# A change to a kernel

A Trainium2 kernel in raw Bass. Each change is traced through the code before it is run; then its result is given, and at the end why.

## The inputs

From the reference program:

~~~python
D_MODEL = 1024
BATCH = 1
SEQ = 512
DEPTH = 2
N_MIXERS = 2
EPS = 1e-6
POOL_WINDOWS = (2, 4, 8, 16)
N_POOL_GROUPS = len(POOL_WINDOWS)
POOL_GROUP_DIM = D_MODEL // N_POOL_GROUPS
HEAD_DIM = 64
N_HEADS = D_MODEL // HEAD_DIM
D_ATTN = N_HEADS * HEAD_DIM
ATTN_PATTERNS = ((128, 1), (512, 4), (2048, 16))
N_ATTN_GROUPS = len(ATTN_PATTERNS)
HEAD_GROUPS = tuple(N_HEADS // N_ATTN_GROUPS + (1 if g < N_HEADS % N_ATTN_GROUPS else 0) for g in range(N_ATTN_GROUPS))
ROPE_THETA = 10000.0
D_FF = -(-8 * D_MODEL // (3 * 256)) * 256
N_POOL_LAYERS = (DEPTH + 1) // 2
N_ATTN_LAYERS = DEPTH // 2
NEG_INF = -1e30
MIX_WIDTH = D_MODEL
SGU_CHUNK = 128
SGU_WIDTH = MIX_WIDTH // 2
SGU_GROUPS = 4
SGU_GROUP_DIM = SGU_WIDTH // SGU_GROUPS
ATT_WIDTH = MIX_WIDTH - SGU_WIDTH
ATT_HEAD_DIM = 64
ATT_HEADS = ATT_WIDTH // ATT_HEAD_DIM
IDX_HEADS = 4
IDX_HEAD_DIM = 64
TOPK_MAX = 256
ROPE_THETA_2 = 500000.0
ROPE_FRACTION = 4
D_FF_2 = 2816
Q_BLOCK = 128
RMS_EPS = 1e-6
def setup_inputs(seed=0):
    out = dict(first_inputs(seed))
    for name, value in second_inputs(seed + 1).items():
        if name != "x":
            out[name + "_2"] = value
    return out
def setup_inputs(seed=0):
    import zlib
    import numpy as np
    out = dict(_drawn_inputs(seed))
    spreads = {}
    factors = {'ada_b_2': 3.999,
     'norm_ffn1_2': 8.0,
     'norm_mix_2': 6.584,
     'sgu_b_2': 8.0,
     'norm_ffn2_2': 8.0,
     'final_norm_2': 2.73}
    for name, (base, spread) in spreads.items():
        noise = np.random.default_rng([zlib.crc32(name.encode()), seed]).standard_normal(out[name].shape)
        drawn = base * np.exp(spread * noise) if base else spread * noise
        out[name] = __import__('jax').numpy.asarray(drawn.astype(out[name].dtype))
    for name, factor in factors.items():
        out[name] = (out[name] * factor).astype(out[name].dtype)
    return out
~~~

## The kernel

This version passes the check below. Parts that the changes do not touch are left out, as marked.

~~~python
from contextlib import ExitStack
import numpy as np
import concourse.bass as bass
from concourse import mybir
P = 128
S = 512
D = 1024
KC = D // P
NB = S // P
DFF = 2816
NF = DFF // P
HD = 64
EPS = 1e-6
NEG = -1e30
TAKEN = -3e38
SLAB = 1024
# ... lines 17 to 23 stand in the diff
ACT = mybir.ActivationFunctionType
ALU = mybir.AluOpType
AX_X = mybir.AxisListType.X
POOL_WINDOWS = (2, 4, 8, 16)
HEAD_GROUPS = ((0, 6), (6, 11), (11, 16))
TOPK = 128
# ... lines 30 to 37 stand in the diff
_at = 0
for _name, _n in (("norm_mix", 16), ("norm_ffn", 16), ("norm_final", 8), ("pool_scale", 8), ("c", 8),
                  ("f1", 16), ("mix2", 16), ("f2", 16), ("final2", 8)):
    VEC_ROWS[_name] = _at
    _at += _n
N_VEC = _at
# ... lines 44 to 77 left out
def two_pi_parts():
    left, parts = 2.0 * np.pi, []
    for bits in (9, 9, 9):
        e = np.floor(np.log2(left))
        step = 2.0 ** (e - bits + 1)
# ... lines 83 to 87 left out
def program(nc, x, norm_mix, norm_ffn, norm_final, pool_w_in, pool_w_group, pool_scale, pool_w_out,
# ... lines 89 to 91 left out
    with ExitStack() as ctx:
# ... lines 93 to 109 left out
        ada_w = place("ada_w", [P, 2, 4, 512])
        ada_acc = place("ada_acc", [P, 512])
# ... lines 112 to 119 left out
        work = place("work", [P, 4, S])
        vec = place("vec", [P, N_VEC])
        adab = place("adab", [P, 2 * N_MOD * KC])
        mod = place("mod", [P, 2 * N_MOD * KC])
# ... lines 124 to 127 left out
        cact = place("cact", [P, KC])
        scratch1 = place("scratch1", [P, 1])
        ada_cols = place("ada_cols", [P, S // 32])
        shift_sums = place("shift_sums", [P, 2, 2, 4])
# ... lines 132 to 134 left out
        ident, quarter_sum, upper = (squares[:, n, :] for n in range(3))
        ada_turned = place("ada_turned", [P, S // 32, 32], at=sq_at)
# ... lines 137 to 141 left out
        sum_f = place("sum_f", [P, 4, 4, S // 2], at=reg + 14 * S * 4)
        T_AT = reg + NF * S * 4
# ... lines 144 to 146 left out
        s_tile = place("s_tile", [P, 4, 2, 4, S // 2], FR, at=T_AT + 3 * SLAB * 4)
# ... lines 148 to 205 left out
        bank = [ctx.enter_context(nc.psum_tensor(f"bank{i}", [P, S], F32)) for i in range(8)]
# ... lines 207 to 211 left out
        s_xin = [sem(f"x_{half}_columns_loaded") for half in ("first", "last")]
# ... lines 213 to 216 left out
        s_used = sem("slab_used_by_pe")
        s_x = sem("x_chunk_ready")
        s_sq = sem("square_ready")
        s_sum = sem("square_added")
# ... lines 221 to 226 left out
        s_hlo = sem("h_lo_ready")
# ... lines 228 to 232 left out
        s_adaload = [sem(f"ada_half{h}_loaded") for h in range(2)]
        s_adastep = sem("ada_partial_sum")
        s_adaturn = sem("ada_sum_turned")
        s_adacols = sem("ada_sum_by_quarters")
        s_adamm = sem("ada_reduced")
        s_mod = sem("modulation_ready")
# ... lines 239 to 279 left out
        s_pv = sem("pv_done")
# ... lines 281 to 288 left out
        s_gate = sem("gate_scaled_by_rstd")
        s_up = sem("up_scaled_by_rstd")
        s_wide = sem("rstd_in_sbuf")
# ... lines 292 to 309 left out
        s_shi = sem("h_block_sum_hi_ready")
# ... lines 311 to 327 left out
        N0, R0 = {}, {}
# ... lines 329 to 354 left out
        for f, w in ((2, ffn1_w_in_2[0]), (3, ffn2_w_in_2[0]), (4, ffn1_w_in_2[1]), (5, ffn2_w_in_2[1])):
# ... lines 356 to 364 stand in the diff
            return q + 1 if q < 4 else q
# ... lines 366 to 374 stand in the diff
        OUT_BANK = {"pool_out": 4, "out0": 0, "out1": 0, "out2": 0}
# ... lines 376 to 399 left out
        O_VECTOR = (6, 8, 10, 12)
        ATT = [dict(nh=16, u0=0, h0=0, nu=len(A0), b=a1), dict(nh=8, u0=len(A0), h0=16 - len(O_VECTOR), p0=16, nu=32, b=a2),
# ... lines 402 to 425 left out
        FILL, at = {}, 2
# ... lines 427 to 449 left out
        def _(sp):
# ... lines 451 to 509 left out
            for layer in range(2):
# ... lines 511 to 518 left out
                dst = raw[:, nk % RAW, :].rearrange("p (k c) -> p k c", c=P)
# ... lines 520 to 538 left out
        def _(pool):
            def ada_loads(u0, u1):
                def halves(u, i=0):
                    w = kview(ada_w_2[u // ADA_UNITS])
                    for half in range(2):
                        if u:
                            pool.wait_ge(s_adastep, 8 * (u - 1) + 4 * half + 4 + 8 * i)
                        pool.dma_start(ada_w[:, half], w[:, 4 * half:4 * half + 4, bass.ds(i * 512 + u % ADA_UNITS * 512, 512)])\
                            .then_inc(s_adaload[half], 16)
                halves(u0)
                with pool.Fori(0, u1 - u0 - 1) as i:
                    halves(u0 + 1, i)
# ... lines 551 to 557 stand in the diff
                        pool.dma_start(a1["masks"][:, (2 + g) * P:(3 + g) * P], masks_c[g, :, 0:P]).then_inc(s_phaseld, 16)
# ... lines 559 to 565 left out
                    .then_inc(s_phaseld, 16)
# ... lines 567 to 573 stand in the diff
                pool.wait_ge(s_actT, AT0[f"proj{m}"] + i + 1)
                if i >= 2:
                    pool.wait_ge(s_rot, RO0[m] + i - 1)
                for h in (0, HD):
                    for to, src in ((h, h + rows), (h + rows, h)):
                        pool.dma_start(side["swap"][to:to + rows, i % 2, :], side["st"][src:src + rows, i % 2, :]).then_inc(s_swap[i % 2], 16)
# ... lines 580 to 589 left out
            for name, v in (("norm_final", norm_final), ("final2", final_norm_2)):
# ... lines 591 to 605 stand in the diff
                swap_halves(1, i)
            for j in range(*POOL_LO):
# ... lines 608 to 614 stand in the diff
                swap_halves(2, i)
            for j in range(*POOL_LO):
                project_lo(2, j)
            pool.wait_ge(s_alo, ACT0[5] + NF)
# ... lines 619 to 621 left out
        def _(act):
# ... lines 623 to 627 left out
            def split_hi(nb, i=0):
                if nb >= n_slabs:
                    return
                r = load_of(nb)
                act.wait_ge(s_load[r % RAW], 16 * (r // RAW + 1) + 16 * i)
                for m in (1, 2):
                    if nb == N0[f"proj{m}"] + 2:
                        act.wait_ge(s_ik2, 32 * m)
                if nb >= SPL:
                    act.wait_ge(s_used, nb - SPL + 1 + 4 * i)
                nc.scalar.activation(w_hi[:, nb % SPL, :], raw_slab(nb), ACT.Copy).then_inc(s_hi, 1)
# ... lines 639 to 671 left out
            def root_table():
                nc.scalar.activation(scratch1[:], small[:, 65:66], ACT.Sqrt)
            def silu_table():
                nc.scalar.activation(scratch1[:], small[:, 65:66], ACT.Silu)
            def norm_tail(q, hname, shift):
                if q == 5:
                    act.wait_ge(s_ratio, 1)
                    nc.scalar.activation(sd4[:, 0, :], sd4[:, 3, :], ACT.Sqrt, bias=small[:, 65:66])
                    nc.scalar.activation(sd4[:, 2, :], sd4[:, 1, :], ACT.Sqrt).then_inc(s_sd, 1)
# ... lines 681 to 687 stand in the diff
                    act.wait_ge(s_htmp, HT0[hname] + k + 1)
                    src = h_f[:, k, :] if hname in KEPT else work[:, k % 4, :]
                    if shift is None:
                        nc.scalar.activation(h_hi[:, k, :], src, ACT.Copy).then_inc(s_hhi, 1)
                    else:
                        if k == 0:
                            act.wait_ge(s_mod, 18 if shift < 72 else 36)
                        nc.scalar.activation(h_hi[:, k, :], src, ACT.Identity,
                                             bias=mod[:, shift + k:shift + k + 1]).then_inc(s_hhi, 1)
# ... lines 697 to 703 left out
            def act_his(f, kk):
                m = N0[f"ffn{f}"] + 4 + 63
                act.wait_ge(s_mul, 22 * order(f) + 2 * kk + 2)
                if kk < 3:
                    act.wait_ge(s_lo, m + (1, 4, 6)[kk] + 1)
                else:
                    for c in (2 * kk, 2 * kk + 1):
                        act.wait_ge(s_used, m + (1, 2, 4, 5)[(c - 6) // 4] + 1)
                for c in (2 * kk, 2 * kk + 1):
# ... lines 713 to 720 stand in the diff
                        x = r + 4 + 4 * p + PRODUCT_LOAD[j]
# ... lines 722 to 726 left out
                    if p == 0 and j < 3 and isinstance(i, int) and i == 0:
                        if j == 2:
                            act.wait_ge(s_used, n + 4)
                    else:
                        act.wait_ge(s_used, m - SLOT_BACK[j] + 1 + 14 * i)
                    nc.scalar.activation(product_slab(f, j)[0], src, ACT.Copy).then_inc(s_hi, 1)
                def sum_hi(x):
                    act.wait_ge(s_ssum, 4 * o + x + 1)
                    if x > 1:
# ... lines 736 to 741 stand in the diff
                    m, e, muls = n + 4 + 7 * p, 30 * o + 3 * p, 22 * o + 2 * (p + 1)
                    one = bank[(1 + p) % 2]
                    act.wait_ge(s_used, m + 1 + 14 * i)
                    act.wait_ge(s_mul, muls - 1 + 4 * i)
                    nc.scalar.activation(work[:, 0, :], one[:], ACT.Copy).then_inc(s_evac, 1)
# ... lines 747 to 775 left out
                sum_hi(1)
# ... lines 777 to 783 stand in the diff
                sum_hi(3)
                with act.Fori(0, 4) as i:
# ... lines 786 to 789 left out
            def ffn(f, q_next):
                nb, at, dt, aa = N0[f"ffn{f}"], AT0[f"ffn{f}"], DT0[f"ffn{f}"], ACT0[f]
                def body(i, first=False):
                    split_hi(nb + 2, i)
                    split_hi(nb + 3, i)
                    if first:
                        deviation(2 * f + 1)
                    for c in range(2):
                        if f < 2:
                            act.wait_ge(s_gate, NF * f + c + 1 + 2 * i)
                            nc.scalar.activation(work[:, c, :], work[:, c, :], ACT.Silu).then_inc(s_actT, 1)
                        else:
                            act.wait_ge(s_used, nb + 2 + 4 * i)
                            nc.scalar.activation(work[:, c, :], bank[c][:], ACT.Silu).then_inc(s_actT, 1)
                    split_hi(nb + 4, i)
                    split_hi(nb + 5, i)
                    for c in range(2):
                        act.wait_ge(s_dveT, dt + c + 1 + 2 * i)
                        nc.scalar.activation(act_hi[:, bass.ds(i * 2 + c, 1), :], work[:, 2 + c:3 + c, :], ACT.Copy).then_inc(s_ahi, 1)
# ... lines 809 to 834 left out
                residual_squares(q_next, (7,))
                if q_next not in SCALED_AFTER:
# ... lines 837 to 846 stand in the diff
                split_hi(nb + 5)
# ... lines 848 to 852 left out
            def project(m, groups, bufs):
# ... lines 854 to 862 left out
                def staged_tiles(g, tiles):
                    for c, (kind, idx) in enumerate(tiles):
                        act.wait_ge(s_used, n + slabs)
                        src = bank[2 * (g % 2) + idx % 2][:]
                        if kind == "ik":
                            rows = slice(HD, HD + IDX_HEADS)
# ... lines 869 to 882 left out
                turning, turned = [], []
                for g, (slabs, tiles) in enumerate(groups + [(0, [])]):
# ... lines 885 to 889 left out
                    for j in range(slabs):
# ... lines 891 to 901 left out
                        if j == 0:
                            for t in turned[1:]:
                                rotated_hi(*t)
                            turned = []
# ... lines 906 to 1100 left out
            for j in range(2):
                split_hi(nb + j + 2)
                for c in range(4 - 4 * j, 8 - 4 * j):
                    act.wait_ge(s_used, nb + j + 1)
                    r = VEC_ROWS["pool_scale"] + c
                    nc.scalar.activation(act_hi[:, c ^ 4, :], bank[c][:], ACT.Identity, scale=vec[:, r:r + 1]).then_inc(s_ahi, 1)
            out_phase("pool_out", 1)
            ffn(0, 2)
# ... lines 1109 to 1114 stand in the diff
            nc.scalar.activation(rstd_all[:], bank[7][:], ACT.Copy).then_inc(s_wide, 1)
            for l in range(2):
# ... lines 1117 to 1146 left out
        def _(dve):
# ... lines 1148 to 1153 left out
            def split_lo(nb, i=0):
                if nb >= n_slabs:
                    return
                dve.wait_ge(s_hi, nb + 1 + 4 * i)
                V.tensor_tensor(w_lo[:, nb % SPL, :], raw_slab(nb), w_hi[:, nb % SPL, :].bitcast(F32),
                                ALU.subtract).then_inc(s_lo, 1)
# ... lines 1160 to 1172 left out
            def rstd_columns(q):
                inv = sd4[:, 1, :]
                if q == 5:
                    first = sd4[:, 3, :]
# ... lines 1177 to 1188 left out
            def gained_lo(q, k):
                r = GAIN_ROW[q] + k
                dve.wait_ge(s_hhi, H0[SCALED_AFTER[q]] + k + 1)
                V.scalar_tensor_tensor(out=h_lo[:, k, :], in0=xT[:, k, :], scalar=vec[:, r:r + 1],
                                       in1=h_hi[:, k, :].bitcast(F32), op0=ALU.mult, op1=ALU.subtract).then_inc(s_hlo, 1)
            def norm_tail(q, hname, gains, shift, ahead):
                rstd_columns(q)
                split_lo(ahead)
                dve.wait_ge(s_spread, 5 if q == 5 else q + 1)
                rstd = bank[6]
                base, ht = H0[hname], HT0[hname]
                def normed(k):
                    return h_f[:, k, :] if hname in KEPT else work[:, k % 4, :]
                for k in range(KC + 1):
                    if k < KC:
                        if k >= 4 and hname not in KEPT:
                            dve.wait_ge(s_hlo, base + k - 3)
                        V.scalar_tensor_tensor(out=normed(k), in0=xT[:, k, :], scalar=gains[:, k:k + 1],
                                               in1=rstd[:], op0=ALU.mult, op1=ALU.mult).then_inc(s_htmp, 1)
                    if k:
                        c = k - 1
                        dve.wait_ge(s_hhi, base + c + 1)
                        sh = 0.0 if shift is None else mod[:, shift + c:shift + c + 1]
                        V.scalar_tensor_tensor(out=h_lo[:, c, :], in0=normed(c), scalar=sh,
                                               in1=h_hi[:, c, :].bitcast(F32), op0=ALU.add, op1=ALU.subtract)\
                            .then_inc(s_hlo, 1)
            def residual(c, src, gate):
                V.scalar_tensor_tensor(out=xT[:, c, :], in0=src, scalar=1.0 if gate is None else gate[:, c:c + 1],
                                       in1=xT[:, c, :], op0=ALU.mult, op1=ALU.add).then_inc(s_x, 1)
            def act_los(f, kk):
                for c in (2 * kk, 2 * kk + 1):
                    dve.wait_ge(s_ahi, ACT0[f] + c + 1)
# ... lines 1221 to 1228 stand in the diff
                    return raw[:, a % RAW, :]
# ... lines 1230 to 1251 left out
                def sum_lo(x):
                    if x > 1:
                        dve.wait_ge(s_shi, 10 * o + 8 + x - 1)
                        V.tensor_tensor(s_tile[:, x, 1], sum_f[:, x], s_tile[:, x, 0].bitcast(F32), ALU.subtract).then_inc(s_slo, 1)
# ... lines 1256 to 1262 stand in the diff
                    m, e, b = n + 4 + 7 * p, 30 * o + 3 * p, p + 1
                    one = bank[(1 + p) % 2]
                    sil = 22 * o + 2 * b
                    def add(at, src, j, copied):
                        dve.wait_ge(s_evac, e + copied + 6 * i)
                        dve.wait_ge(s_used, m + j + 1 + 14 * i)
                        V.tensor_tensor(work[:, at, :], work[:, at, :], src[:], ALU.add).then_inc(s_comb, 1)
# ... lines 1270 to 1325 left out
                with dve.Fori(0, 4) as i:
                    body(0, i)
# ... lines 1328 to 1374 stand in the diff
                    split_lo(nb + 3, i)
                    if first:
                        rstd_columns(2 * f + 1)
                        dve.wait_ge(s_spread, 2 * f + 2)
                        V.tensor_copy(rstd_all[:], bank[6][:]).then_inc(s_wide, 1)
                        dve.wait_ge(s_wide, f + 1)
# ... lines 1381 to 1396 left out
                    for c in range(2):
# ... lines 1398 to 1401 left out
                        else:
                            dve.wait_ge(s_used, nb + 4 + 4 * i)
                            V.tensor_tensor(work[:, 2 + c, :], work[:, c, :], bank[2 + c][:], ALU.mult).then_inc(s_dveT, 1)
                    for c in range(2):
                        dve.wait_ge(s_ahi, aa + c + 1 + 2 * i)
                        V.tensor_tensor(act_lo[:, bass.ds(i * 2 + c, 1), :], work[:, 2 + c:3 + c, :],
                                        act_hi[:, bass.ds(i * 2 + c, 1), :].bitcast(F32), ALU.subtract).then_inc(s_alo, 1)
                if f in BLOCKED:
# ... lines 1410 to 1416 stand in the diff
                    modulation_gains(0)
                def down_done(half, c):
                    if c < 3:
                        dve.wait_ge(s_down, 6 * f + 3 * half + c + 1)
                    else:
                        dve.wait_ge(s_used, nb + 44 + 11 * (half + 1))
                for s in range(22):
                    if f in BLOCKED and s + 3 < NF // 2:
                        act_los(f, s + 3)
# ... lines 1426 to 1432 stand in the diff
                    if f in (2, 4) and 15 <= s < 20:
# ... lines 1434 to 1469 left out
            def modulation_gains(l):
# ... lines 1471 to 1481 left out
                V.tensor_scalar(coefs[:, l, 3, :], mod[:, m + 16:m + 24], 0.5, None, ALU.mult)
                link(V.tensor_scalar(coefs[:, l, 4, :], mod[:, m + 64:m + 72], 0.5, None, ALU.mult))
# ... lines 1484 to 1498 stand in the diff
            def rope_tables(m, step):
# ... lines 1500 to 1523 left out
            def project(m, groups, bufs):
# ... lines 1525 to 1528 left out
                def scaled_values(tiles, masks=0):
                    first = post[0]
# ... lines 1531 to 1908 left out
            def window(j, n):
# ... lines 1910 to 1913 left out
                for step in range(g + 1):
                    sh, dst = 2 ** step, winA[:, step % 2, :]
# ... lines 1916 to 1948 left out
            out_phase("pool_out", 1, None)
            ffn(0, 2, None)
# ... lines 1951 to 1956 stand in the diff
                q = 5 + 3 * l
                ffn(2 + 2 * l, q + 1, coefs[:, l, 3, :])
# ... lines 1959 to 1980 left out
        def _(pe):
            T = nc.tensor
# ... lines 1983 to 1992 left out
            def first_pair(nb, banks, mh, ml, hi_ready, lo_ready, between=None):
                def both(k, parts):
                    hi, lo = slab(nb + k // 4, 256)
                    for c in range(2):
                        at = slice(c * P, (c + 1) * P)
                        dst, wh, wl = bank[banks[c]][:], hi[:, k % 4, at], lo[:, k % 4, at]
# ... lines 1999 to 2034 left out
            def square_sums(q):
                blocks = [slice(b * P, (b + 1) * P) for b in range(NB)]
                sums = [(q, sumsq[:], sq[:, 0, :], 0, blocks)]
                if q == 2:
                    sums.append((q, sumsq[:], sq[:, 0, :], NB, [slice(r, S, 4) for r in range(4)]))
                if q == 4:
                    sums.append((5, work[:, 0, :], work[:, 1, :], NB, blocks))
                for n, total, _, at, tokens in sums:
# ... lines 2043 to 2054 stand in the diff
                            ins = T.matmul(bank[7][:, at + b:at + b + 1], last[:, tokens[b]], ones[:, 0:1], start=False,
                                           stop=n == sums[-1][0] and at == sums[-1][3] and b == NB - 1)
# ... lines 2057 to 2066 left out
            def mean(q):
                pe.wait_ge(s_x, 8 * (4 if q == 5 else q) + 4)
                keep_warm(12 if q == 5 else 3)
                square_sums(4 if q == 5 else q)
                keep_warm(6)
                spread(q)
                keep_warm(4)
                pe.wait_ge(s_htmp, HT0[f"n{q}"] + 1)
                keep_warm(5)
            def blocked_ffn(f, hname):
# ... lines 2077 to 2084 left out
                def product(p, j, i):
                    m, e, b = n + 4 + 7 * p + j, 30 * o + 3 * p, p + 1
                    one = bank[(1 + p) % 2]
                    dst = (one, bank[2], one, bank[3], one, bank[2], one)[j]
# ... lines 2089 to 2120 left out
                        for j in range(7):
                            product(p, j, i)
# ... lines 2123 to 2136 stand in the diff
                    q = 2 * f + 1
                    if first and f < 2:
                        pe.wait_ge(s_x, 8 * q + 6)
                    if first:
                        first_pair(nb, (0, 1), h_hi, h_lo, H0[hname], H0[hname])
                    else:
                        pair(nb, (0, 1), h_hi, h_lo, None, i)
                    if not first:
                        pe.wait_ge(s_dveT, dt + 2 * i)
                    if first and f < 2:
                        square_sums(q)
                        half_pair(nb + 2, 0, (2, 3), h_hi, h_lo, None, i)
                        spread(q)
                        half_pair(nb + 2, 1, (2, 3), h_hi, h_lo, None, i)
                    else:
                        pair(nb + 2, (2, 3), h_hi, h_lo, None, i)
                    if ada:
                        if isinstance(i, int):
                            ada_matmul(done + i, bank[7])
                        else:
                            ada_matmul(done, bank[7], i)
                if f in BLOCKED:
# ... lines 2159 to 2165 stand in the diff
                def down(half, kk, i=0, loop=False, signal=False, step=2):
                    n = nb + 44 + 11 * half + kk
                    hi, lo = slab(n, 512)
                    pe.wait_ge(s_lo, n + 1 + step * i)
                    if half == 0:
# ... lines 2171 to 2177 stand in the diff
                                mh, ml = act_hi[:, bass.ds(i * 2 * step + k, 1), :], act_lo[:, bass.ds(i * 2 * step + k, 1), :]
                            else:
                                mh, ml = act_hi[:, k:k + 1, :], act_lo[:, k:k + 1, :]
                            dst = bank[(4 if half == 0 else 0) + c][:].rearrange("p (o s) -> p o s", o=1)
                            ins = mm3(dst, hi[:, j, c * P:(c + 1) * P],
                                      lo[:, j, c * P:(c + 1) * P], mh, ml, kk == 0 and j == 0, signal and j == 1)
# ... lines 2184 to 2212 stand in the diff
                            for c in range(4):
# ... lines 2214 to 2221 stand in the diff
                for s, v in free:
                    pe.wait_ge(s, v)
                for j in range(4):
# ... lines 2225 to 2230 stand in the diff
                        pair(nb + 2 * j, (first, first + 1), mh, ml, ready if j == 0 else None)
            free_x = {"pool_out": 8, "out0": 24, "out1": 56, "out2": 80}
            def project(m, groups, bufs, hname):
# ... lines 2234 to 2236 left out
                counts, turned = [], []
# ... lines 2238 to 2545 left out
            for j in range(2):
# ... lines 2547 to 2551 left out
                for g in range(2):
                    for c in range(2):
                        t = 4 * (1 - j) + 2 * g + c
                        for k in range(2):
# ... lines 2556 to 2558 left out
                            ins = mm3(bank[t][:], hi[:, 2 * g + k, c * P:(c + 1) * P], lo[:, 2 * g + k, c * P:(c + 1) * P],
# ... lines 2560 to 2570 stand in the diff
                q = 5 + 3 * l
                ffn(2 + 2 * l, ["n5", "n8"][l])
# ... lines 2573 to 2609 left out
~~~

## The check

Each version is built for the chip and then run in the instruction-level simulator with its race detector on. The run must end, and the outputs must be finite and agree with the reference within bounds. A version can fail by a data race, a semaphore race, a deadlock, NaN or inf, wrong values, a read of memory that it has not written, or a refusal by the build. The simulator fills memory that was never written with NaN and refuses most reads of bytes that still belong to an earlier tile.

## Change 1, to the kernel above

~~~diff
--- before.py
+++ after.py
@@ -17,7 +17,7 @@
 RAW = 4
 SPL = 2
 POOL_LO = (13, 23)
-BLOCKED = (2, 3, 4, 5)
+BLOCKED = (1, 2, 3, 4, 5)
 F32 = mybir.dt.float32
 FR = mybir.dt.float32r
 I32 = mybir.dt.int32
@@ -30,8 +30,12 @@
 SGU_GROUPS = 4
 IDX_HEADS = 4
 N_MOD = 9
-ADA_GATE_UP = {0: 0, 1: 15}
-ADA_DOWN = {0: range(10, 15), 1: range(25, 30), 2: range(30, 32), 3: range(32, 36)}
+ADA_FIRST = 1
+ADA_DOWN = {}
+_at = 12
+for _f, _starts in ((0, (0, 2, 4, 6, 8, 11, 14, 17)), (1, (0, 4, 8, 11, 14, 17)), (2, (0, 4, 8, 11)), (3, (0, 4, 8, 11, 14, 17))):
+    ADA_DOWN[_f] = [(_at + _n, _s, _s + 3) for _n, _s in enumerate(_starts)]
+    _at += len(_starts)
 ADA_UNITS = 2 * N_MOD
 OFF_U, OFF_VA, OFF_Q, OFF_K, OFF_V, OFF_IQ, OFF_IK, OFF_IW = 0, 512, 1024, 1536, 2048, 2560, 2816, 2880
 VEC_ROWS = {}
@@ -356,9 +360,9 @@
             gate_of[f], up_of[f] = w[:, 0:DFF], w[:, DFF:2 * DFF]
         H0 = {name: 8 * i for i, name in enumerate(
             ["n0", "n1", "n2", "attn0", "n3", "n5", "n6", "attn1", "n7", "n8", "n9", "attn2", "n10"])}
-        KEPT = [{2: "n5", 3: "n7", 4: "n8", 5: "n10"}[f] for f in BLOCKED]
-        HT0 = {name: 8 * i for i, name in enumerate(["n5", "n6", "n7", "n8", "n9", "n10"])}
-        SCALED_AFTER = {0: "n0", 1: "n1", 2: "n2", 3: "n3"}
+        KEPT = [{1: "n3", 2: "n5", 3: "n7", 4: "n8", 5: "n10"}[f] for f in BLOCKED]
+        HT0 = {name: 8 * i for i, name in enumerate(["n3", "n5", "n6", "n7", "n8", "n9", "n10"])}
+        SCALED_AFTER = {0: "n0", 1: "n1", 2: "n2"}
         GAIN_ROW = {0: VEC_ROWS["norm_mix"], 1: VEC_ROWS["norm_ffn"], 2: VEC_ROWS["norm_mix"] + KC, 3: VEC_ROWS["norm_ffn"] + KC}
         X_BANKS = (2, 3, 4, 6)
         def nth(q):
@@ -366,9 +370,9 @@
         def sq_count(q, k):
             return 24 + 2 * k + q - 3 if q in (4, 5) else 8 * (q - 1) + k + 1
         def sum_count(q, k):
-            return 7 * (q - 1) + k if q < 4 else (21 + 2 * (k - 1) + q - 3 if q < 6 else 33 + 5 * (q - 6) + k)
+            return 7 * (q - 1) + k if q < 4 else (19 + 2 * (k - 1) + q - 3 if q < 6 else 31 + 5 * (q - 6) + k)
         def last_added(q):
-            return 7 if q < 4 else (6 if q < 6 else 5)
+            return 7 if q < 3 else (6 if q in (4, 5) else 5)
         OT0 = [0, 8, 12]
         SPREAD_BANKS = (6, 7, 4, 5)
         ON0 = [0, 9, 17]
@@ -551,7 +555,7 @@
             def mix_tables(m):
                 pool.wait_ge(s_used, N0[f"proj{m}"])
                 if m == 0:
-                    pool.wait_ge(s_adastep, 8 * ADA_GATE_UP[1])
+                    pool.wait_ge(s_adastep, 8 * ADA_DOWN[1][0][0])
                     pool.dma_start(a1["cos"][:], rope_c.rearrange("p (n s) -> p n s", s=S)).then_inc(s_phaseld, 16)
                     pool.dma_start(a1["masks"][:, 0:3 * P], masks_c[0, :, 0:3 * P]).then_inc(s_phaseld, 16)
                     for g in (1, 2):
@@ -567,7 +571,7 @@
             def positions(m):
                 pool.wait_ge(s_used, N0[f"ffn{2 * m}"] + 74)
                 if m == 1:
-                    pool.wait_ge(s_adastep, 8 * ADA_DOWN[3][0])
+                    pool.wait_ge(s_adastep, 8 * ADA_DOWN[3][0][0])
                 pool.dma_start(side["ang"][:, 3, :].bitcast(I32), positions_2[0:1, :].to_broadcast([P, S])).then_inc(s_pos, 16)
             def swap_halves(m, i):
                 rows = HD // 2 if m == 0 else HD // 8
@@ -591,15 +595,14 @@
                 r = VEC_ROWS[name]
                 pool.dma_start(vrows[r:r + KC, :], v.rearrange("(k p) -> k p", p=P)).then_inc(s_vecs2, 16)
             pool.wait_ge(s_win, 8)
-            ada_loads(0, ADA_GATE_UP[1])
+            ada_loads(0, ADA_UNITS)
+            ada_loads(ADA_UNITS, ADA_DOWN[1][0][0])
             mix_tables(0)
             for i in range(16):
                 swap_halves(0, i)
-            pool.wait_ge(s_pv, ATT[1]["p0"])
-            ada_loads(ADA_GATE_UP[1], ADA_UNITS)
-            ada_loads(ADA_UNITS, ADA_DOWN[2][0])
-            pool.wait_ge(s_used, N0["ffn2"] + 74)
-            ada_loads(ADA_DOWN[2][0], ADA_DOWN[3][0])
+            for f in (1, 2):
+                pool.wait_ge(s_used, N0[f"ffn{f}"] + 74)
+                ada_loads(ADA_DOWN[f][0][0], ADA_DOWN[f + 1][0][0])
             positions(1)
             mix_tables(1)
             for i in range(11):
@@ -608,7 +611,7 @@
                 project_lo(1, j)
             pool.wait_ge(s_pv, ATT[2]["p0"])
             pool.wait_ge(s_used, N0["ffn3"] + 74)
-            ada_loads(ADA_DOWN[3][0], 2 * ADA_UNITS)
+            ada_loads(ADA_DOWN[3][0][0], 2 * ADA_UNITS)
             positions(2)
             mix_tables(2)
             for i in range(11):
@@ -681,7 +684,7 @@
                 else:
                     act.wait_ge(s_mean, nth(q) - 1)
                     nc.scalar.activation(sd4[:, 0, :], bank[7][:, 0:NB], ACT.Sqrt, bias=small[:, 65:66]).then_inc(s_sd, 1)
-                if shift is not None and shift % 72 != 24:
+                if hname in KEPT:
                     silu_table()
                 base = H0[hname]
                 for k in range(KC):
@@ -713,8 +716,8 @@
                     nc.scalar.activation(act_hi[:, c, :], act_f[:, c, :], ACT.Copy).then_inc(s_ahi, 1)
             def blocked_ffn(f):
                 n, r, o = N0[f"ffn{f}"], R0[f"ffn{f}"], order(f)
-                shift = {2: 0, 3: 48, 4: 72, 5: 120}[f]
-                l, which = shift // 72, shift % 72 // 48
+                shift = {1: None, 2: 0, 3: 48, 4: 72, 5: 120}[f]
+                l, which = (shift // 72, shift % 72 // 48) if shift is not None else (0, 0)
                 def product_hi(p, j, i):
                     m = n + 4 + 7 * p + j
                     if j in PRODUCT_LOAD:
@@ -736,6 +739,9 @@
                         nc.scalar.activation(s_tile[:, x, 0], sum_f[:, x], ACT.Copy).then_inc(s_shi, 1)
                         return
                     for k in range(4):
+                        if shift is None:
+                            nc.scalar.activation(s_tile[:, x, 0, k, :], sum_f[:, x, k, :], ACT.Copy).then_inc(s_shi, 1)
+                            continue
                         add = shift_sums[:, l, which, k:k + 1] if x == 0 else mod[:, shift + 4 + k:shift + 5 + k]
                         nc.scalar.activation(s_tile[:, x, 0, k, :], sum_f[:, x, k, :], ACT.Identity, bias=add).then_inc(s_shi, 1)
                 def body(p, i, last=False):
@@ -777,7 +783,7 @@
                 product_hi(0, 1, 0)
                 for c in range(2):
                     act.wait_ge(s_used, n + 2)
-                    act.wait_ge(s_hlo, H0[{2: "n5", 3: "n7", 4: "n8", 5: "n10"}[f]] + KC)
+                    act.wait_ge(s_hlo, H0[KEPT[o]] + KC)
                     nc.scalar.activation(work[:, c, :], bank[c][:], ACT.Silu).then_inc(s_sil, 1)
                 sum_hi(2)
                 product_hi(0, 2, 0)
@@ -837,10 +843,15 @@
                     split_hi(nb + 67)
             def out_phase(name, q_next):
                 nb = N0[name]
+                if q_next not in SCALED_AFTER:
+                    root_table()
                 for j in range(4):
                     split_hi(nb + 2 * j + 2)
-                    split_hi(nb + 2 * j + 3)
+                    if j < 3 or q_next in SCALED_AFTER:
+                        split_hi(nb + 2 * j + 3)
                     residual_squares(q_next, (2 * j, 2 * j + 1))
+                if q_next not in SCALED_AFTER:
+                    split_hi(nb + 9)
             def out_rest(name, q_next):
                 nb = N0[name]
                 root_table()
@@ -1109,6 +1120,7 @@
             project(0, A1_GROUPS, a1)
             dilated_attention()
             out_phase("out0", 3)
+            norm_tail(3, "n3", None)
             ffn(1, 4)
             norm_tail(5, "n5", 0)
             act.wait_ge(s_spread, 6)
@@ -1221,8 +1233,8 @@
                     V.tensor_tensor(act_lo[:, c, :], act_f[:, c, :], act_hi[:, c, :].bitcast(F32), ALU.subtract).then_inc(s_alo, 1)
             def blocked_ffn(f):
                 n, r, o = N0[f"ffn{f}"], R0[f"ffn{f}"], order(f)
-                shift = {2: 0, 3: 48, 4: 72, 5: 120}[f]
-                l, which = shift // 72, shift % 72 // 48
+                shift = {1: None, 2: 0, 3: 48, 4: 72, 5: 120}[f]
+                l, which = (shift // 72, shift % 72 // 48) if shift is not None else (0, 0)
                 def loaded(p, x, i):
                     a = r + 4 + 4 * p + x
                     dve.wait_ge(s_load[a % RAW], 16 * (a // RAW + 1) + 32 * i)
@@ -1256,7 +1268,10 @@
                         return
                     for k in range(4):
                         dve.wait_ge(s_shi, 10 * o + 4 * x + k + 1)
-                        add = shift_sums[:, l, which, k:k + 1] if x == 0 else mod[:, shift + 4 + k:shift + 5 + k]
+                        if shift is None:
+                            add = 0.0
+                        else:
+                            add = shift_sums[:, l, which, k:k + 1] if x == 0 else mod[:, shift + 4 + k:shift + 5 + k]
                         V.scalar_tensor_tensor(out=s_tile[:, x, 1, k, :], in0=sum_f[:, x, k, :], scalar=add,
                                                in1=s_tile[:, x, 0, k, :].bitcast(F32), op0=ALU.add, op1=ALU.subtract).then_inc(s_slo, 1)
                 def body(p, i, last=False):
@@ -1328,47 +1343,46 @@
                     body(1, i)
                 body(0, 4)
                 body(1, 4, True)
+            def ada_half(done, half, i=0):
+                dve.wait_ge(s_adaload[half], 16 * (done + 1) + 16 * i)
+                for j in range(4):
+                    k = 4 * half + j
+                    if k:
+                        dve.wait_ge(s_adastep, 8 * done + k + 8 * i)
+                    w = ada_w[:, half, j, :]
+                    if k == 0:
+                        ins = V.tensor_scalar(ada_acc[:], w, cact[:, 0:1], None, ALU.mult)
+                    else:
+                        ins = V.scalar_tensor_tensor(out=ada_acc[:], in0=w, scalar=cact[:, k:k + 1], in1=ada_acc[:],
+                                                     op0=ALU.mult, op1=ALU.add)
+                    ins.then_inc(s_adastep, 1)
+            def ada_sum(done, turned, i=0):
+                dve.wait_ge(s_adastep, 8 * done + 8 + 8 * i)
+                V.transpose(turned, ada_acc[:]).then_inc(s_adaturn, 1)
+                dve.wait_ge(s_adaturn, done + 1 + i)
+                V.tensor_reduce(ada_cols[:], turned.rearrange("p (b r) -> p b r", r=32), AX_X, ALU.add).then_inc(s_adacols, 1)
+            def ada_out(done, src, i=0):
+                dve.wait_ge(s_adamm, done + 1 + i)
+                for r in range(4):
+                    rows = slice(32 * r, 32 * r + 32)
+                    ins = V.tensor_tensor(mod[rows, bass.ds(i * 4 + 4 * done, 4)],
+                                          src[rows, 0:S // 32].rearrange("p (j r) -> p r j", r=4)[:, r, :],
+                                          adab[rows, bass.ds(i * 4 + 4 * done, 4)], ALU.add)
+                ins.then_inc(s_mod, 1)
             def ffn(f, q_next, gate):
                 nb, at, dt, aa = N0[f"ffn{f}"], AT0[f"ffn{f}"], DT0[f"ffn{f}"], ACT0[f]
-                def ada_half(done, half, i=0):
-                    dve.wait_ge(s_adaload[half], 16 * (done + 1) + 16 * i)
-                    for j in range(4):
-                        k = 4 * half + j
-                        if k:
-                            dve.wait_ge(s_adastep, 8 * done + k + 8 * i)
-                        w = ada_w[:, half, j, :]
-                        if k == 0:
-                            ins = V.tensor_scalar(ada_acc[:], w, cact[:, 0:1], None, ALU.mult)
-                        else:
-                            ins = V.scalar_tensor_tensor(out=ada_acc[:], in0=w, scalar=cact[:, k:k + 1], in1=ada_acc[:],
-                                                         op0=ALU.mult, op1=ALU.add)
-                        ins.then_inc(s_adastep, 1)
-                def ada_sum(done, turned, i=0):
-                    dve.wait_ge(s_adastep, 8 * done + 8 + 8 * i)
-                    V.transpose(turned, ada_acc[:]).then_inc(s_adaturn, 1)
-                    dve.wait_ge(s_adaturn, done + 1 + i)
-                    V.tensor_reduce(ada_cols[:], turned.rearrange("p (b r) -> p b r", r=32), AX_X, ALU.add).then_inc(s_adacols, 1)
-                def ada_out(done, src, i=0):
-                    dve.wait_ge(s_adamm, done + 1 + i)
-                    for r in range(4):
-                        rows = slice(32 * r, 32 * r + 32)
-                        ins = V.tensor_tensor(mod[rows, bass.ds(i * 4 + 4 * done, 4)],
-                                              src[rows, 0:S // 32].rearrange("p (j r) -> p r j", r=4)[:, r, :],
-                                              adab[rows, bass.ds(i * 4 + 4 * done, 4)], ALU.add)
-                    ins.then_inc(s_mod, 1)
                 def ada_in_down(s):
-                    starts = (0, 4, 8, 11, 15) if len(ADA_DOWN.get(f, ())) > 4 else (0, 4, 11, 15)
-                    for u, first in zip(ADA_DOWN.get(f, ()), starts):
-                        if s == first + (3 if first == 8 else 4):
-                            ada_out(u, bank[0 if first < 8 else 4])
-                    for u, first in zip(ADA_DOWN.get(f, ()), starts):
-                        if s == first:
+                    for u, start, after in ADA_DOWN.get(f, ()):
+                        if s == after:
+                            ada_out(u, bank[0 if after < 11 else 4])
+                    for u, start, after in ADA_DOWN.get(f, ()):
+                        if s == start:
                             ada_half(u, 0)
-                        if s == first + 1:
+                        if s == start + 1:
                             ada_half(u, 1)
                             ada_sum(u, work[:, 3, :])
                 def body(i, ada, first=False):
-                    done = ADA_GATE_UP.get(f, 0) - 1
+                    done = ADA_FIRST
                     split_lo(nb + 2, i)
                     if ada:
                         ada_half(done, 0, i)
@@ -1410,7 +1424,7 @@
                     blocked_ffn(f)
                     nb += 30
                 else:
-                    body(0, False, True)
+                    body(0, True, True)
                     with dve.Fori(1, NF // 2) as i:
                         body(i, True)
                 if f == 1:
@@ -1426,7 +1440,7 @@
                     if s < (21 if q_next is None or q_next in SCALED_AFTER else 20):
                         split_lo(nb + 44 + s + 2)
                     if f == 2 and 7 <= s < 11:
-                        dve.wait_ge(s_wide, 3)
+                        dve.wait_ge(s_wide, 2)
                         for k in (2 * s - 14, 2 * s - 13):
                             V.scalar_tensor_tensor(out=xT[:, k, :], in0=xT[:, k, :], scalar=gain("norm_final")[:, k:k + 1],
                                                    in1=rstd_all[:], op0=ALU.mult, op1=ALU.mult).then_inc(s_x, 1)
@@ -1484,15 +1498,26 @@
             def out_phase(name, q_next, gate):
                 nb, dt = N0[name], DT0[name]
                 for j in range(4):
-                    split_lo(nb + 2 * j + 2)
+                    if j < 3 or q_next in SCALED_AFTER:
+                        split_lo(nb + 2 * j + 2)
                     if j < 3:
                         split_lo(nb + 2 * j + 3)
                     for c in (2 * j, 2 * j + 1):
                         dve.wait_ge(s_used, nb + 2 * j + 2)
                         residual(c, bank[OUT_BANK[name] + c % 4][:], gate)
                         if c:
-                            gained_lo(q_next, c - 1)
+                            if q_next in SCALED_AFTER:
+                                gained_lo(q_next, c - 1)
                             add_square(q_next, c - 1)
+                    if name == "pool_out" and j == 1:
+                        ada_half(0, 0)
+                        ada_half(0, 1)
+                        ada_sum(0, ada_turned[:].rearrange("p b r -> p (b r)"))
+                    if name == "pool_out" and j == 3:
+                        ada_out(0, bank[0])
+                if q_next not in SCALED_AFTER:
+                    split_lo(nb + 8)
+                    return
                 split_lo(nb + 9)
                 gained_lo(q_next, 7)
                 add_square(q_next, 7)
@@ -1951,6 +1976,8 @@
             project(0, A1_GROUPS, a1)
             dilated_attention()
             out_phase("out0", 3, None)
+            r = VEC_ROWS["norm_ffn"] + KC
+            norm_tail(3, "n3", vec[:, r:r + KC], None, N0["ffn1"] + 1)
             ffn(1, 4, None)
             norm_tail(5, "n5", coefs[:, 0, 0, :], 0, N0["ffn2"] + 1)
             for l in range(2):
@@ -2043,12 +2070,12 @@
                     pe.wait_ge(s_sum, sum_count(n, last_added(n)))
                     for b in range(NB):
                         ins = T.matmul(bank[7][:, at + b:at + b + 1], total[:, tokens[b]], ones[:, 0:1], start=at + b == 0,
-                                       stop=q < 4 and at == sums[-1][3] and b == NB - 1)
-                if q >= 6:
+                                       stop=q < 3 and at == sums[-1][3] and b == NB - 1)
+                if q == 3 or q >= 6:
                     pe.wait_ge(s_sq, sq_count(q, 6))
                     for b in range(NB):
                         T.matmul(bank[7][:, b:b + 1], sq[:, 1, blocks[b]], ones[:, 0:1], start=False, stop=False)
-                if q >= 4:
+                if q >= 3:
                     for n, _, last, at, tokens in sums:
                         pe.wait_ge(s_sq, sq_count(n, 7))
                         for b in range(NB):
@@ -2123,14 +2150,14 @@
                 for p in range(2):
                     for j in range(7):
                         product(p, j, 4)
+            def ada_matmul(u, dst, i=0):
+                pe.wait_ge(s_adacols, u + 1 + i)
+                if u > 0 or not isinstance(i, int):
+                    pe.wait_ge(s_mod, u + i)
+                T.matmul(dst[:, 0:S // 32], quarter_sum[:], ada_cols[:], start=True, stop=True).then_inc(s_adamm, 1)
             def ffn(f, hname):
                 nb, at, dt, aa = N0[f"ffn{f}"], AT0[f"ffn{f}"], DT0[f"ffn{f}"], ACT0[f]
-                done = ADA_GATE_UP.get(f, 0) - 1
-                def ada_matmul(u, dst, i=0):
-                    pe.wait_ge(s_adacols, u + 1 + i)
-                    if u > 0 or not isinstance(i, int):
-                        pe.wait_ge(s_mod, u + i)
-                    T.matmul(dst[:, 0:S // 32], quarter_sum[:], ada_cols[:], start=True, stop=True).then_inc(s_adamm, 1)
+                done = ADA_FIRST
                 def body(i, ada, first=False):
                     if not first:
                         pe.wait_ge(s_actT, at + 2 * i)
@@ -2159,7 +2186,7 @@
                     blocked_ffn(f, hname)
                     nb += 30
                 else:
-                    body(0, False, True)
+                    body(0, True, True)
                     body(1, True)
                     with pe.Fori(2, NF // 2) as i:
                         body(i, True)
@@ -2171,7 +2198,7 @@
                         pe.wait_ge(s_alo, aa + 2 * kk + 2 + 2 * step * i)
                     for c in range(4):
                         if f < 2 and half == 0 and kk == 0 and c == 3:
-                            pe.wait_ge(s_mod, ADA_DOWN[f][0])
+                            pe.wait_ge(s_mod, ADA_DOWN[f][0][0])
                         for j in range(2):
                             k = 2 * kk + j
                             if loop:
@@ -2184,29 +2211,30 @@
                         if signal and c < 3:
                             ins.then_inc(s_down, 1)
                     ins.then_inc(s_used, 1)
-                for half in range(2):
-                    units = list(ADA_DOWN.get(f, ()))
-                    if half and units:
-                        pe.wait_ge(s_mod, units[1] + 1)
-                    down(half, 0)
-                    if half and len(units) > 2:
-                        pe.wait_ge(s_x, 8 * (2, 4, 6, 8)[f] + 1)
-                        if len(units) > 4:
-                            ada_matmul(units[2], bank[4])
-                    if half == 0 and units:
-                        if f in BLOCKED:
+                units = ADA_DOWN.get(f, ())
+                for n in range(22 if units else 0):
+                    half, kk = n // 11, n % 11
+                    if n == 11:
+                        pe.wait_ge(s_mod, max(u for u, _, after in units if after < 11) + 1)
+                    down(half, kk, signal=kk == 10)
+                    for u, _, after in units:
+                        if after != n:
+                            continue
+                        if n >= 11:
+                            pe.wait_ge(s_x, 8 * (2, 4, 6, 8)[f] + 1)
+                        elif f in BLOCKED:
                             pe.wait_ge(s_mul, 22 * order(f) + 22)
                         else:
-                            pe.wait_ge(s_gate, NF * (f + 1))
-                    if units[2 * half:]:
-                        with pe.Fori(0, 2) as i:
-                            for kk in range(1, 5):
-                                down(half, kk, i, True, step=4)
-                            ada_matmul(units[-2 * half], bank[4 * half], i)
-                    else:
-                        with pe.Fori(0, 4) as i:
-                            down(half, 1, i, True)
-                            down(half, 2, i, True)
+                            pe.wait_ge(s_gate, NF)
+                        ada_matmul(u, bank[0 if n < 11 else 4])
+                if units:
+                    pe.wait_ge(s_mod, units[-1][0] + 1)
+                    return
+                for half in range(2):
+                    down(half, 0)
+                    with pe.Fori(0, 4) as i:
+                        down(half, 1, i, True)
+                        down(half, 2, i, True)
                     if f == 5 and half == 1:
                         pe.wait_ge(s_x, 8 * 11 + 4)
                         for b in range(NB):
@@ -2214,8 +2242,6 @@
                                 ins = T.transpose(bank[4 + b][:, c * P:(c + 1) * P], xT[:, c, b * P:(b + 1) * P], ident)
                             ins.then_inc(s_first, 1)
                     down(half, 9)
-                    if half and len(units) > 2:
-                        pe.wait_ge(s_mod, units[-1] + 1)
                     down(half, 10, signal=True)
             def out_phase(name, mh, ml, ready, free, between=None):
                 nb, dt = N0[name], DT0[name]
@@ -2225,6 +2251,8 @@
                     if j >= 2:
                         pe.wait_ge(s_x, free_x[name] + 2 * (j - 1))
                     first = OUT_BANK[name] + 2 * (j % 2)
+                    if name == "pool_out" and j == 3:
+                        ada_matmul(0, bank[0])
                     if j == 0 and between is not None:
                         first_pair(nb, (first, first + 1), mh, ml, H0["attn0"], H0["attn0"], between)
                     else:
@@ -2560,11 +2588,13 @@
                                       p_hi[:, src, :], p_lo[:, src, :], k == 0, k == 1)
                 ins.then_inc(s_used, 1)
             out_phase("pool_out", act_hi, act_lo, (s_alo, 0), [(s_alo, 4)])
+            pe.wait_ge(s_mod, 1)
             ffn(0, "n1")
             project(0, A1_GROUPS, a1, "n2")
             dilated_attention()
             out_phase("out0", a1["out_hi"], a1["out_lo"], (s_hlo, H0["attn0"]), [(s_pt, ATT[1]["u0"]), (s_exp, ATT[1]["u0"])],
                       lambda k: spread_pair(4 + k) if k < 4 else None)
+            mean(3)
             ffn(1, "n3")
             mean(5)
             for l in range(2):
~~~

### Trace

1. The hunks in order.
- BLOCKED gains ffn 1.
- The ADA tables become ADA_FIRST=1 and (unit, start, after) triples from unit 12.
- KEPT and HT0 gain n3, and SCALED_AFTER drops 3.
- `sum_count` and `last_added` are renumbered.
- Pool: the unit bounds of the loads change, and a wait on `s_pv` becomes one on `s_used`.
- ACT: the silu condition, shift None in `blocked_ffn`, `out_phase` with `root_table`, and `norm_tail(3)`.
- DVE: shift None, the ada helpers hoisted, `ada_in_down`, `body(0, True, True)`, `s_wide` 3 to 2, unit 0 inside `pool_out` (`ada_w`, `ada_acc`, `ada_turned`, `ada_cols`, bank 0), and `norm_tail(3)`.
- PE: `square_sums` for q=3, `ada_matmul` hoisted, the unrolled down phase (banks 0 and 4), unit 0 in `pool_out`, a wait on `s_mod`, and `mean(3)`.

2. Units. Unit 0 runs in `pool_out`. The bodies use done=1 with i=0..10, so units 1..11. ADA_DOWN gives 12..19, 20..25, 26..29 and 30..35, which is 36 in all, equal to 2*ADA_UNITS. Layer 0 needs 18 units for `act.wait_ge(s_mod, 18 ...)`, and ffn0 ends at 20. The counts close.

3. Pool loads. `ada_loads(0, 18)` and `(18, 20)` serve `pool_out` (unit 0) and ffn0. `mix_tables(0)` then waits `s_adastep` 160, met by unit 19. Units 20..25 load after `s_used` N0["ffn1"]+74, which is 30 blocked slabs plus 44, the start of down. The PE reaches that count before it needs unit 20: its first wait, `s_mod` at 20 for c == 3, is already met. No cycle is seen.

4. Sums for q=3. `last_added(3)` is 5 and `sum_count(3,5)` is 14+5=19. For q=4, k=1 it is 19+0+1=20. For q=5, k=6 it is 19+10+2=31. For q=6, k=1 it is 32. The sequence has no gap, provided `add_square` skips k=6 for q=3; its body is left out. The PE then takes chunk 6 from `sq[:, 1, ...]` and chunk 7 from `sq[:, 0, ...]` in bank 7. Squares therefore alternate slots, with chunk 7 in slot 0 and chunk 6 in slot 1.

5. `out_phase("out0", 3)`. ACT splits nb+2..nb+8, does squares 6 and 7, then nb+9. DVE splits nb+2..nb+7, nb+8 after the loop, and nb+9 in `norm_tail` through `ahead` = N0["ffn1"]+1. `split_hi(nb+8)` needs `s_used` nb+7, which the first slab of j=3 gives after `split_lo(nb+6)`. `split_hi(nb+9)` needs nb+8, given by the second slab after `split_lo(nb+7)`. No cycle.

6. `norm_tail(3)` and `mean(3)`. HT0["n3"] is 0, and the PE waits `s_htmp` 1, which the first DVE op gives. DVE waits `s_spread` 4, the fourth spread. h_f is chosen since n3 is in KEPT. With shift None, ACT copies and DVE adds 0.0. In `blocked_ffn` the None branches keep four increments per x, so `10 * o + 4 * x + k + 1` still fits.

7. `s_wide`. ffn1 no longer runs the unblocked body that incremented it. ffn0 gives 1, and the ACT copy of bank 7 gives 2. The wait of 2 fits.

8. Down of ffn0. Unit 12: halves at s=0 and 1, matmul after n=3 into bank 0, out at s=3. At s=3 `ada_out` precedes the `ada_sum` of unit 13, so `ada_cols` is rewritten only after `s_adamm` 13. At n=11 the PE waits `s_mod` 16, which frees bank 0 before down(1,0). Unit 16 goes to bank 4 after `s_x` 17, that is, after the residual of chunk 0. Last, unit 19: start 17, after 20, final wait `s_mod` 20. Where DVE issues residual 0 is left out; the old table also put a unit's out at s=11 (start 8 plus 3) after the same `s_x` wait, so that position is not new. `ada_sum` writes `work[:, 3, :]`, which is free of `sq`. Closed as far as printed.

9. Bank 7 in `body(0, True, True)`. PE order is `square_sums`, `spread`, second half pair, `ada_matmul(1, bank[7])`. ACT's read of bank 7 columns feeds the rstd that `spread` needs, so the overwrite comes later. The write of `ada_turned` sits in left-out lines.

10. Unit 0 in `pool_out`, PE side. Output banks are 4..7. Bank 0 last held the group projection, read by ACT into `act_hi`, and the (s_alo, ...) waits precede j=3. `ada_matmul(0, bank[0])` waits `s_adacols` 1. DVE gives it at j=1, before j=3. `pe.wait_ge(s_mod, 1)` precedes the bank-0 write of ffn0. Closed.

11. Unit 0 in `pool_out`, DVE side. After c=3, DVE runs `ada_half(0, 0)`, `ada_half(0, 1)` and `ada_sum(0, ada_turned...)`. Question: who else uses those bytes? `ada_turned = place("ada_turned", [P, S // 32, 32], at=sq_at)` is 512 fp32 values, 2048 bytes per partition, at `sq_at`. The placing line of `sq` is left out. The name puts `ada_turned` on `sq`, and 2048 bytes are exactly slot 0. The printed uses agree: in down, where residual squares are live, `ada_in_down` turns into `work[:, 3, :]` and avoids `ada_turned`.

12. Trace at j=1. DVE: residual(2), add_square(1); residual(3), add_square(2). residual(3) raises `s_x`, which lets ACT run `residual_squares(q_next, (2 * j, 2 * j + 1))` for chunk 3. By step 4, chunk 3, odd, goes to slot 0, free since add_square(1). add_square(3) comes only at j=2, c=4. Between them DVE runs eight multiply steps, each behind `s_adastep`, then `V.transpose(turned, ada_acc[:])`.

13. Is the transpose ordered with ACT's write of square 3? DVE's printed waits here are `s_adaload` and `s_adastep`, which pool and DVE raise. The last `s_sq` wait that could precede is for square 2. The ACT side waits on `s_x` and slot release, not on `s_adaturn`. Both write slot 0 with no edge. The Trainium skill's overview says the engines run in parallel and synchronize only through semaphores, and calls unsynced concurrent access to one memory a real hazard. If ACT wrote first, add_square(3) would add turned data and spoil the mean of q=1, but the unordered pair is met before any output.

14. Other new accesses: `cact` and `adab` are read earlier than before, and the lines that fill them are left out. `0.0` as the scalar of `scalar_tensor_tensor` is an immediate, legal on VectorE. The activation Copy without bias is legal.

15. Weighing. The semaphore renumbering, unit counts, banks and slab order hold together. The weak place is unit 0's transpose into `ada_turned` at `sq_at` while the squares for q=1 are live. The reservation is that the line defining `sq_at` is not printed; if it named some other free area, the rest would pass. The forecast is a data race between ACT's square of chunk 3 and DVE's transpose in `out_phase("pool_out", 1, None)`.

Verdict before the run: it fails with a data race (chance of passing: 38 in 100).

### Result

The version failed with a data race.

~~~text
RaceCondition: Single-core race (core 0)
WRITE(ada_turned_75) without proper synchronization with prior op WRITE(sq_58) which is Activation instruction #65, but this WRITE is only synchronized with Activation instructions through #64.
Prior Instruction I-1574 : ACT Activation wait:S[square_added]>=1 out=[dt.float32@sq_58_set:[[1024, 128], [1, 512]]] in=[dt.float32@xT_49_set+1536:[[4096, 128], [1, 512]], 0, 1, 0] func=ActivationFunctionType.Square  update:S[square_ready]++1
Current Instruction I-5532 : DVE StreamTranspose wait:S[ada_partial_sum]>=8 out=[dt.float32@ada_turned_75_set:[[512, 128], [1, 512]]] in=[dt.float32@ada_acc_56_set:[[512, 128], [1, 512]]]  update:S[ada_sum_turned]++1
~~~

## Trying a fix

Step 13 found this fault. The message's ACT instruction #65 is its square of chunk 3 (`xT_49_set+1536`) into slot 0 of `sq_58`; DVE's transpose waits only for `ada_partial_sum`. A repair must move the turned sum off `sq`; `work[:, 3, :]`, used by `ada_in_down`, serves.

~~~diff
--- before.py
+++ after.py
@@ -1513,5 +1513,5 @@
                         ada_half(0, 0)
                         ada_half(0, 1)
-                        ada_sum(0, ada_turned[:].rearrange("p b r -> p (b r)"))
+                        ada_sum(0, work[:, 3, :])
                     if name == "pool_out" and j == 3:
                         ada_out(0, bank[0])
~~~

The transpose no longer touches `sq`, so the squares for q=1 and unit 0 share no bytes. `work[:, 3, :]` has the same 512 values, and its next printed writer is DVE in ffn0. No count changes. The risk is a left-out user of `work` during `pool_out`, or a fault that the race hid, such as `adab` being read before it is filled or a race in `norm_tail(3)`. A pass is somewhat more likely than not. Chance of passing: 60 in 100.

The patched version passed the check.

The pass confirms in the simulator that `work[:, 3, :]` was free at this point, which the try could not read from the left-out lines; the patched version was not run on a chip. The patch cures the fault: the transpose leaves `sq`, no wait is added, and unit 0 still runs inside `pool_out`, so nothing of the change is given up. The try said that a repair must move the turned sum off `sq`; that is too strong. Summing unit 0 after the last square is added would be another place, but `ada_matmul(0, bank[0])` and `ada_out(0, bank[0])` would have to move too.

## Why change 1 failed

The rule that decides the case comes from the message and from the Trainium skill's overview page: unsynchronized access by two engines to one memory is a hazard. The wait on `s_adastep`, which DVE itself raises, does not order the transpose after ACT's square of chunk 3.

In the passing kernel `out_phase` ran no ada unit, so `ada_turned` was likely used only after the squares were consumed; those lines are left out.

A chip could be harmed (not run): a late transpose would replace square 3 before it is added, and a square landing between transpose and reduce would spoil unit 0's sums.

The trace in hindsight. The forecast was right, by the true cause. Steps 11 to 13 decided it.

Step 12 is false in "eight multiply steps, each behind `s_adastep`": the code has `if k:`, so seven of the eight wait on it, and the first waits only on `s_adaload`. The finding is unaffected.

Step 11 inferred the overlap from a name and a size, because the line defining `sq_at` is left out; the message settles it, and also chunk 3's slot. Steps 4, 8, 9, 13 and 14 also lean on left-out lines. The patched version's pass supports the counts of steps 2 to 10 in the simulator only. No second fault showed.

To carry over. When a helper that writes an aliased scratch tile is moved into an earlier phase, list who is using the shared bytes there. Order the scratch write after the last write and the last read of the data that those bytes hold, and order the next write by another user after the last read of the scratch. The order may come directly or through another engine's waits. Otherwise give the helper scratch that nobody uses there.
